# A change to a kernel

A Trainium2 kernel in raw Bass. Each change is traced through the code before it is run; then its result is given, and at the end why.

## The inputs

From the reference program:

~~~python
D_MODEL = 1024
BATCH = 1
SEQ = 256
DEPTH = 1
HEAD_DIM = 64
SB_HEADS = 4
DSA_HEADS = 4
NSA_HEADS = 4
BRANCH_WIDTH = 4 * HEAD_DIM
IDX_HEADS = 4
IDX_DIM = 64
DSA_TOPK = 256
CMP_LEN = 32
CMP_STRIDE = 16
CMP_HIDDEN = 128
SEL_LEN = 64
SEL_TOPN = 16
WINDOW = 512
N_MEM = 256
MEM_HEADS = 4
MEM_HEAD_DIM = 64
D_FF = ((8 * D_MODEL + 3 * 256 - 1) // (3 * 256)) * 256
Q_BLOCK = 128
ROPE_THETA = 10000.0
RMS_EPS = 1e-6
FORCED_SCORE = 1e4
IN_SPLITS = (
    ('q_a', SB_HEADS * HEAD_DIM), ('k_a', SB_HEADS * HEAD_DIM), ('v_a', SB_HEADS * HEAD_DIM),
    ('q_b', DSA_HEADS * HEAD_DIM), ('k_b', HEAD_DIM), ('v_b', HEAD_DIM),
    ('q_idx', IDX_HEADS * IDX_DIM), ('k_idx', IDX_DIM), ('w_idx', IDX_HEADS),
    ('q_c', NSA_HEADS * HEAD_DIM), ('k_cmp', HEAD_DIM), ('v_cmp', HEAD_DIM),
    ('k_sel', HEAD_DIM), ('v_sel', HEAD_DIM), ('k_win', HEAD_DIM), ('v_win', HEAD_DIM),
    ('g_c', NSA_HEADS * 3),
    ('g_merge', 3 * D_MODEL),
)
FOX_HEADS = 8
def setup_inputs(seed=0):
    out = dict(first_inputs(seed))
    for name, value in second_inputs(seed + 1).items():
        if name != "x":
            out[name + "_2"] = value
    return out
def setup_inputs(seed=0):
    import zlib
    import numpy as np
    out = dict(_drawn_inputs(seed))
    spreads = {}
    factors = {'cmp_pos_k': 8.0,
     'cmp_pos_v': 3.814,
     'norm_mem_q': 8.0,
     'norm_mem_kv': 6.516,
     'q_norm_gain_2': 8.0,
     'k_norm_gain_2': 8.0,
     'fox_out_gain_2': 8.0,
     'ret_out_gain_2': 8.0}
    for name, (base, spread) in spreads.items():
        noise = np.random.default_rng([zlib.crc32(name.encode()), seed]).standard_normal(out[name].shape)
        drawn = base * np.exp(spread * noise) if base else spread * noise
        out[name] = __import__('jax').numpy.asarray(drawn.astype(out[name].dtype))
    for name, factor in factors.items():
        out[name] = (out[name] * factor).astype(out[name].dtype)
    return out
~~~

## The kernel

This version passes the check below. Parts that the changes do not touch are left out, as marked.

~~~python
from contextlib import ExitStack
import numpy as np
import concourse.bass as bass
from concourse import mybir
F32 = mybir.dt.float32
F32R = mybir.dt.float32r
ALU = mybir.AluOpType
ACT = mybir.ActivationFunctionType
X = mybir.AxisListType.X
P = 128
T = 256
NT = T // P
D = 1024
KD = D // P
# ... lines 15 to 22 left out
NC = (T - CMP_LEN) // CMP_STRIDE + 1
W_COLS = 256
ROWS = 256
BLOCK = KD * W_COLS
RAW, SPLIT = 4, 3
D_FF = 2816
FH, RH, RD = 8, 4, 128
AUG = HD + 2
# ... lines 31 to 36 stand in the diff
                    cos2=128, sin2=128, nsin2=128, cmpneg=2 * NC, cmp01=2 * NC, decay=RH * 2 * P)
CONST_AT = dict(zip(CONST_WIDTHS, np.cumsum([0] + list(CONST_WIDTHS.values())).tolist()))
# ... lines 39 to 71 left out
def plan():
# ... lines 73 to 83 left out
    where = {b: s for s, b in enumerate(blocks)}
    table, raw, split_to = [], [], [0]
    def add(*step):
        table.append(step)
    def split(upto):
        while split_to[0] <= min(upto, len(blocks) - 1):
            s = split_to[0]
            add("round", s)
            add("residue", s)
            raw.append(("split", s))
            split_to[0] += 1
# ... lines 95 to 100 left out
    def block(*b, evac_now=True, ahead=True, hidden_first=False, between=None):
        s = where[b]
        split(s)
        if between:
            add("block", s, 0)
            steps(between)
            add("block", s, 1)
        else:
            add("block", s)
        if hidden and hidden_first:
            add("hidden", hidden.pop(0))
        if ahead:
            split(s + 2)
        if hidden and not hidden_first:
            add("hidden", hidden.pop(0))
        if evac_now and b[0] not in ("up", "out", "mem_o", "ffn_out", "out2", "mlp_out"):
            evac(s)
    def steps(some):
        for step in some:
            if step[0] == "split":
                split(where[step[1:]])
            else:
                if step[0] == "cmp_product" and step[2] == 0:
                    raw.append(("cmp_w1", step[1]))
                add(*step)
                if step[0] == "pv" and step[1] in UNIT_ENDS:
                    add("o_group", UNIT_ENDS[step[1]])
# ... lines 128 to 193 left out
    add("stick", 0), add("stick", 1)
    add("rope1", 1)
    block("proj", 6)
# ... lines 197 to 219 stand in the diff
    block("gate", 9, between=[("pv", 8), ("pv", 9)])
    steps([("turn_p", 10), ("turn_p", 11), ("scores", 0), ("scores", 1)])
    block("gate", 10, between=[("pv", 10), ("pv", 11)])
# ... lines 223 to 232 stand in the diff
    add("merge", 1, 2), add("merge", 1, 3)
    block("up", 1, ahead=False)
# ... lines 235 to 262 left out
    evac(where["mem_v",])
    for u in range(12, 16):
# ... lines 265 to 273 stand in the diff
    table = parts["ffn"] = []
    block("ffn_in", 0, evac_now=False, ahead=False)
    sum_squares(3)
# ... lines 277 to 284 stand in the diff
        block("ffn_in", 2 * i)
# ... lines 286 to 301 left out
    after = {0: [], 1: [("rope2", 0)], 2: [("diag", 4)], 3: [("rstd_row", 4), ("rope2", 1)],
# ... lines 303 to 339 stand in the diff
    evac(where["mlp_in", 1])
    for i in range(2, 16):
        block("mlp_in", i, evac_now=False)
# ... lines 343 to 395 left out
    up = np.reshape(w["w_up"][0], (-1, D))
    of = dict(
        proj=lambda j: columns(w["w_in"][0], 256 * j, min(256, PROJ - 256 * j)),
        gate=lambda j: columns(w["w_in"][0], GM + 256 * j),
        mem_k=lambda j: columns(w["w_mem_kv"][0], 0), mem_v=lambda j: columns(w["w_mem_kv"][0], 256),
        mem_q=lambda j: columns(w["w_mem_q"][0], 0), mem_o=lambda j: whole_rows(w["w_mem_o"][0], 0),
        up=lambda j: whole_rows(up, j), out=lambda j: whole_rows(w["w_out"][0], j), ffn_in=ffn_in,
        ffn_out=lambda j: whole_rows(w["w_ffn_out"][0], j),
        proj2=lambda j: columns(w["w_in_2"][0], *PROJ2_BLOCKS[j]),
        out2=lambda j: whole_rows(w["w_out_2"][0], j), mlp_in=lambda j: columns(w["w_mlp_in_2"][0], 256 * j),
        mlp_out=lambda j: whole_rows(w["w_mlp_out_2"][0], j), ada=lambda j: columns(w["w_ada_2"][0], 256 * j),
        cmp_w1=lambda j: w["cmp_w1_v" if j else "cmp_w1_k"][0].reshape(16, P, P).transpose(1, 0, 2).reshape(P, -1))
    stream = np.zeros((len(raw_order), P, BLOCK), np.float32)
# ... lines 409 to 413 left out
def two_blocks_kernel(nc, d, stream, consts_dram, out_dram):
    parts, blocks, where, raw_order = plan()
    table = [step for part in parts.values() for step in part]
    with ExitStack() as ctx:
        names = {}
        def sb(stack, name, shape, dt=F32):
            return stack.enter_context(nc.sbuf_tensor("sb_" + name, shape, dt))
        def sem(name):
            if name not in names:
                names[name] = ctx.enter_context(nc.semaphore(name))
            return names[name]
        raw = sb(ctx, "raw", [P, RAW, BLOCK])
# ... lines 426 to 430 left out
        u_hi_x = sb(ctx, "u_hi", [P, KD, T + 2], F32R)
        u_lo_x = sb(ctx, "u_lo", [P, KD, T + 2], F32R)
        u_hi, u_lo = u_hi_x[:, :, 0:T], u_lo_x[:, :, 0:T]
# ... lines 434 to 437 left out
        masked = sb(ctx, "masked", [P, 2, 512])
        prob = sb(ctx, "prob", [P, 2, 512])
        prob_t = sb(ctx, "prob_t", [P, 2, 512])
        const = sb(ctx, "const", [P, DECAY_AT])
        mod = sb(ctx, "mod", [P, 48])
# ... lines 443 to 454 left out
        def scope(stack, *specs):
            return [sb(stack, *s) for s in specs]
# ... lines 457 to 460 left out
        proj, = scope(first, ("proj", [P, NT, PROJ]))
        s = ExitStack()
        mem_t, mem_t_hi, mem_t_lo, turned_hi, turned_lo = scope(s, ("mem_t", [P, KD, T]), ("mem_t_hi", [P, KD, T], F32R),
                                          ("mem_t_lo", [P, KD, T], F32R), ("turned_hi", [P, 2, T], F32R),
# ... lines 465 to 476 stand in the diff
        ff = ExitStack()
        hid_hi, hid_lo, hid, act_out, shift_hi, shift_lo = scope(
# ... lines 479 to 485 left out
        ret_t, fox_t, proj2, gains, logit, soft, logit_t, fstat, decays = scope(
            second, ("ret_t", [P, 2 * RH, T]), ("fox_t", [P, 2 * FH, T]), ("proj2", [P, NT, PROJ2]),
            ("gains", [P, 2 * HD + FH + 1024]), ("logit", [P, NT, FH]), ("soft", [P, NT, FH]), ("logit_t", [FH, T]),
            ("fstat", [P, 5, NT * FH]), ("decays", [P, RH * 2 * P]))
# ... lines 490 to 493 left out
        raw_loaded = [sem(f"raw{r}_loaded") for r in range(RAW)]
# ... lines 495 to 497 left out
        ident = cst("ident")
# ... lines 499 to 508 left out
        fox_rows = [fox_out[:, t, 0:512] for t in range(NT)]
        ret_rows = [proj2[:, t, RK:RK + 512] for t in range(NT)]
# ... lines 511 to 534 left out
        def wait_filled(eng, key):
            b, n, _ = lease[key]
            eng.wait_ge(filled[b], n)
            return banks[b]
        def free(ins, key):
            return ins.then_inc(freed[lease[key][0]], 1)
        def wait_evacuated(eng, key):
            b, _, n = lease[key]
            eng.wait_ge(freed[b], n)
# ... lines 544 to 550 left out
        def run(engine_steps):
            for step in table:
                if step[0] in engine_steps:
                    engine_steps[step[0]](*step[1:])
# ... lines 555 to 559 left out
        def u_of(n):
            return (mem_t_hi, mem_t_lo) if n == 1 else (u_hi, u_lo)
        def prob_of(u):
# ... lines 563 to 568 stand in the diff
        @block.tensor
        def _(pe):
            def claim(key, bank):
                if bank in POOL:
                    turn_of[bank] ^= 1
                    bank = POOL[bank][turn_of[bank]]
                if uses[bank]:
                    pe.wait_ge(freed[bank], uses[bank])
                uses[bank] += 1
                lease[key] = (bank, fills[bank] + 1, uses[bank])
                stay_warm(banks[bank], IDLE.get(key, 0))
                return banks[bank]
# ... lines 581 to 583 left out
            def fill(ins, key):
                b = lease[key][0]
                fills[b] += 1
                ins.then_inc(filled[b], 1)
# ... lines 588 to 593 left out
            def product(out, terms):
                n = len(terms)
                for i, (a_hi, a_lo, b_hi, b_lo) in enumerate(terms):
                    nc.tensor.matmul(out, a_hi, b_hi, start=(i == 0), stop=False)
                    nc.tensor.matmul(out, a_hi, b_lo, start=False, stop=False)
                    last = nc.tensor.matmul(out, a_lo, b_hi, start=False, stop=(i == n - 1))
                return last
# ... lines 601 to 607 left out
            def weights(s):
                if s >= 2:
                    pe.wait_ge(sem("lo_ready"), s)
                w = blocks[s]
                return shaped(hi[:, s % SPLIT, :], w, s), shaped(lo[:, s % SPLIT, :], w, s)
# ... lines 613 to 644 left out
            def accumulate(s, cut, group, x_hi, x_lo, k0, first, last_one):
                w_hi, w_lo = weights(s)
# ... lines 647 to 662 left out
            def take(s, cut=None):
                kind, j = blocks[s][0], blocks[s][-1]
                key = ("block", s)
                if kind == "proj2" and PROJ2_BLOCKS[j][0] == FF:
# ... lines 667 to 672 stand in the diff
                    bank = j if kind == "proj" and j < 4 else j + 1 if kind == "proj2" and j < 3 else "stream"
# ... lines 674 to 691 left out
                else:
# ... lines 693 to 697 left out
                    elif kind == "out2":
                        wait_evacuated(pe, ("turn_mixed", j))
                        part = mixed[:, int(j < 2)]
                        args = (part[:, 0], part[:, 1], 2 * (j % 2), j == 2, j == 1)
                    elif kind == "mem_o":
                        claim((kind, 0), 0)
                        wait_evacuated(pe, ("turn_o", 3))
# ... lines 705 to 814 left out
            def rstd_row(n):
# ... lines 816 to 819 left out
            def turn_qk(i):
                ps = claim(("turn_qk", i), "turn")
                kind = TURNS[i][0]
                if kind in ("QA", "KA"):
                    wait_evacuated(pe, ("block", where["proj", 0 if kind == "QA" else 1]))
# ... lines 825 to 828 left out
                for m in range(2):
                    for t in range(NT):
                        out = ps[:, m * T + t * P:m * T + t * P + P]
                        if kind in at:
                            last = nc.tensor.transpose(out, proj[:, t, at[kind] + m * P:at[kind] + m * P + P], ident)
                        else:
# ... lines 835 to 840 stand in the diff
                    wait_evacuated(pe, ("turn_qk", 0))
                    wait_evacuated(pe, ("turn_qk", 1))
# ... lines 843 to 845 left out
                fill(nc.tensor.matmul(ps[:, T:T + P], k[:, P:T], q[:, P:T], start=True, stop=True), ("stick", hd))
            def suffix(hd):
# ... lines 848 to 850 left out
                nc.tensor.matmul(ps[:, T:T + P], cst("suffix"), l[:, T:T + P], start=True, stop=True)
                nc.tensor.matmul(ps[:, 0:P], cst("suffix"), l[:, 0:P], start=True, stop=True)
                nc.tensor.matmul(ps[:, P:T], cst("suffix"), l[:, P:T], start=True, stop=False)
                fill(nc.tensor.matmul(ps[:, P:T], ones[:, :], l[:, T:T + P], start=False, stop=True), ("suffix", hd))
            def pv_stick(hd):
                pe.wait_ge(sem("exp_done"), hd + 1)
                if hd == 0:
                    claim(("o", 0), O_BANK[0])
                    wait_evacuated(pe, ("block", where["proj", 2]))
# ... lines 860 to 866 left out
            def index(t):
                n = P * (t + 1)
                for i in range(2):
                    ps = claim(("index", t, i), "score")
                    if t == 0 and i == 0:
                        wait_evacuated(pe, ("turn_qk", 4))
# ... lines 873 to 898 left out
            def cmp_kv():
                pe.wait_ge(sem("cmp_hid_ready"), 1)
                pe.wait_ge(sem("w2_loaded"), 16 * 3)
                ps = claim(("cmp_kv",), "turn")
                nc.tensor.matmul(ps[:, 0:NC], w2k[:, :, :].rearrange("p a b -> p (a b)"), hid_k[:, :],
                                 start=True, stop=True)
                fill(nc.tensor.matmul(ps[:, HD:2 * HD], hid_v[:, :, :].rearrange("p a b -> p (a b)"), w2v[:, :],
                                      start=True, stop=True), ("cmp_kv",))
# ... lines 907 to 1027 left out
            def forget_sum():
                ps = claim(("forget_sum",), "turn")
                pe.wait_ge(sem("log_f_ready"), 1)
                nc.tensor.matmul(ps[:, 0:FH], cst("prefix"), soft[:, 0, :], start=True, stop=True)
                nc.tensor.matmul(ps[:, FH:2 * FH], cst("prefix"), soft[:, 1, :], start=True, stop=False)
                fill(nc.tensor.matmul(ps[:, FH:2 * FH], ones[:, :], soft[:, 0, :], start=False, stop=True),
                     ("forget_sum",))
# ... lines 1035 to 1052 left out
            def ret_scores(hd):
                if hd == 0:
                    for i in range(4):
                        wait_evacuated(pe, ("turn_ret", i))
# ... lines 1057 to 1061 left out
            def ret_pv(hd):
                wait_evacuated(pe, ("ret_scores", hd))
# ... lines 1064 to 1073 left out
            def turn_mixed(c):
                ps = claim(("turn_mixed", c), "turn")
                pe.wait_ge(sem("mix_done"), NT if c >= 2 else 2 * NT)
                for k in range(2):
                    for t in range(NT):
                        f = (2 * (c % 2) + k) * P
# ... lines 1080 to 1086 stand in the diff
                     turn_fox=turn_fox, turn_ret=turn_ret, ret_scores=ret_scores, ret_pv=ret_pv,
                     turn_mixed=turn_mixed))
        @block.scalar
        def _(act):
# ... lines 1091 to 1095 left out
            def first_round(c):
                n = slice(512 * c, 512 * c + 512)
                act.wait_ge(sem(f"first{c}_loaded"), 16)
                nc.scalar.copy(hi[:, 0, n], raw[:, 0, n]).then_inc(sem("first_hi"), 1)
            def round_half(i):
                n = slice(BLOCK // 2 * i, BLOCK // 2 * (i + 1))
                act.wait_ge(sem(f"half{i}_loaded"), 16)
                nc.scalar.copy(hi[:, 1, n], raw[:, 1, n]).then_inc(sem("hi_ready" if i else "half_hi"), 1)
            def round_block(s):
# ... lines 1105 to 1108 left out
                nc.scalar.copy(hi[:, s % SPLIT, 0:n], x[:, 0:n]).then_inc(sem("hi_ready"), 1)
            def by_rstd(dst, both, n, key):
                act.wait_ge(sem("rstd_ready"), RSTD_ORDER[n] + 1)
                for t in range(NT):
                    last = nc.scalar.activation(dst[:, t, :], both[:, t, :], ACT.Copy, scale=rstd[:, n, t:t + 1])
                free(last, key)
            def evac(s):
# ... lines 1116 to 1121 left out
                    nc.scalar.activation(g, g, ACT.Tanh, scale=0.5).then_inc(sem("gate_ready"), 1)
# ... lines 1123 to 1125 left out
                if kind == "ffn_in":
# ... lines 1127 to 1129 left out
                    nc.scalar.activation(act_out[:, j % 2, 0:T], masked[:, j % 2, 0:T], ACT.Silu) \
                        .then_inc(sem("silu_ready"), 1)
# ... lines 1132 to 1138 stand in the diff
                elif kind == "proj2" and PROJ2_BLOCKS[j][0] == FF:
                    free(nc.scalar.copy(logit_t[:, :], ps[0:FH, 0:T]), key)
# ... lines 1141 to 1155 left out
            def u_split(n, c):
# ... lines 1157 to 1164 left out
                for k in (2 * c, 2 * c + 1):
                    nc.scalar.activation(u_of(n)[0][:, k, :], source_of(n)[:, k, :], ACT.Copy, scale=gain_col(n, k)) \
                        .then_inc(sem(f"u{n}_hi" if n < 5 else f"raw{n}_hi"), 1)
            def shift(i):
# ... lines 1169 to 1175 left out
            def evac_raw(n):
                if n == 5:
                    ps = wait_filled(act, ("shift", 5))
                    free(nc.scalar.copy(before_relu[:, 0:T], ps[:, 0:T]), ("shift", 5))
                else:
                    wait_evacuated(act, ("shift", 6))
# ... lines 1182 to 1190 left out
            def rstd_row(n):
                ps = wait_filled(act, ("rstd_row", n))
                free(nc.scalar.copy(rstd_bc[:, ROW_SLOT[n], :], ps[:, 0:T]), ("rstd_row", n))
            def c_act_():
# ... lines 1195 to 1200 stand in the diff
                    for r in (0, HD):
                        last = nc.scalar.copy(qk_t[r:r + HD, 2 * i:2 * i + 2, :],
# ... lines 1203 to 1207 left out
            def stick(hd):
# ... lines 1209 to 1219 left out
            def suffix(hd):
                act.wait_ge(sem("stick_summed"), hd + 1)
# ... lines 1222 to 1228 stand in the diff
                act.wait_ge(sem("cmp_poly_ready"), i + 1)
                nc.scalar.activation(hid_t[:, i, 0:NC], hid_t[:, i, 0:NC], ACT.Tanh,
                                     scale=float(np.sqrt(2 / np.pi))).then_inc(sem("cmp_tanh_ready"), 1)
            def cmp_kv():
                ps = wait_filled(act, ("cmp_kv",))
                nc.scalar.copy(kc_t[:, :], ps[:, 0:NC])
                free(nc.scalar.copy(vc[:, :], ps[:, HD:2 * HD]), ("cmp_kv",))
# ... lines 1236 to 1239 left out
            def turn_cmp_p():
                ps = wait_filled(act, ("turn_cmp_p",))
                free(nc.scalar.copy(cmp_in[:, 1, :], ps[:, 0:T]), ("turn_cmp_p",))
            def scores(u):
# ... lines 1244 to 1249 left out
                if kind == "mem":
                    src, by = wait_filled(act, ("scores", u)), mem_scale[:, t:t + 1]
# ... lines 1252 to 1256 left out
            def turn_p(u):
                kind, t, _ = UNITS[u]
                n, q = 2 * P * (NT if kind == "mem" else t + 1), EXP_ORDER[u]
                ps = wait_filled(act, ("turn_p", u))
# ... lines 1261 to 1265 left out
            def turn_to(dst, key):
                ps = wait_filled(act, key)
                nc.scalar.copy(dst, ps[:, :].rearrange("p (m n) -> p m n", m=2)).then_inc(sem("turn_hi"), 1)
            def turn_o(c):
                turn_to((turned_hi[:, :, :], u_hi[:, 2:4, :], u_hi[:, 4:6, :], mem_t_hi[:, 0:2, :])[c], ("turn_o", c))
            def turn_mixed(c):
# ... lines 1272 to 1278 left out
            def forget():
                wait_evacuated(act, ("forget",))
# ... lines 1281 to 1283 left out
            def turn_fox(i):
                ps = wait_filled(act, ("turn_fox", i))
                free(nc.scalar.copy(fox_t[0:AUG, 2 * i:2 * i + 2, :],
                                    ps[0:AUG, :].rearrange("p (m n) -> p m n", m=2)), ("turn_fox", i))
            def turn_ret(i):
# ... lines 1289 to 1307 stand in the diff
            def link(ins):
# ... lines 1309 to 1316 left out
            def rstd_of(n):
                for m in ((5, 4) if n == 5 else (n,)):
                    wait_evacuated(pool, ("ssq_cols", n))
                    nc.gpsimd.tensor_tensor(rstd[:, m, :], mean_square[:, m, :], mhalf[:, 0:NT], ALU.pow) \
                        .then_inc(sem("rstd_ready"), 1)
            def merge(i, c):
# ... lines 1323 to 1329 stand in the diff
                pool.wait_ge(sem("head_squares"), i + 1)
                inverse_root(fstat[:, i, 0:n], fstat[:, i, 0:n], RD if i == 2 else HD).then_inc(sem("head_rstd"), 1)
            run(dict(rstd=rstd_of, merge=merge, fox_square=head_stat, mix=lambda part, t: head_stat(2 + part + t)))
        @block.vector
        def _(dve):
# ... lines 1335 to 1345 left out
            def first_residue(c):
                n = slice(512 * c, 512 * c + 512)
                dve.wait_ge(sem("first_hi"), c + 1)
                tt(lo[:, 0, n], raw[:, 0, n], f32(hi[:, 0, n]), ALU.subtract).then_inc(sem("first_lo"), 1)
# ... lines 1350 to 1507 left out
            def turn_o(c):
                up = (turned_hi[:, :, :], u_hi[:, 2:4, :], u_hi[:, 4:6, :], mem_t_hi[:, 0:2, :])[c]
                dst = (turned_lo[:, :, :], u_lo[:, 2:4, :], u_lo[:, 4:6, :], mem_t_lo[:, 0:2, :])[c]
                turn_to(up, dst, ("turn_o", c))
            def turn_mixed(c):
                part, two = mixed[:, int(c < 2)], slice(2 * (c % 2), 2 * (c % 2) + 2)
# ... lines 1514 to 1522 left out
            def rope(x, a, b, cos, sin, nsin):
# ... lines 1524 to 1527 left out
                link(tt(b[:, :, 1, :], x[:, :, 0, :], sin.unsqueeze(1).broadcast_to(half), ALU.mult))
# ... lines 1529 to 1535 stand in the diff
                    else:
                        x = proj[:, t, c0:c0 + heads * HD].rearrange("p (h c) -> p h c", h=heads)
# ... lines 1538 to 1546 left out
            def stick(hd):
                b = hd % 2
                ps = wait_filled(dve, ("stick", hd))
# ... lines 1550 to 1555 left out
                wait_evacuated(dve, ("stick", hd))
# ... lines 1557 to 1561 left out
            def suffix(hd):
                b = hd % 2
                ps = wait_filled(dve, ("suffix", hd))
# ... lines 1565 to 1585 left out
            def topk(t, part):
# ... lines 1587 to 1595 left out
            def turn_cmp(i):
# ... lines 1597 to 1607 left out
            def cmp_hidden(i):
# ... lines 1609 to 1613 left out
                link(ts(x[:, 0:NC], x[:, 0:NC], x[:, NC:NC + 1], None, ALU.add))
# ... lines 1615 to 1621 stand in the diff
                ts(hid_k[:, :], hid_t[:, 0, 0:NC], 0.5, None, ALU.mult)
                ts(hid_v[:, :, 0:NC], hid_t[:, 1, 0:NC].unsqueeze(1).broadcast_to([P, 4, NC]), 0.5, None,
                   ALU.mult).then_inc(sem("cmp_hid_ready"), 1)
# ... lines 1625 to 1640 left out
            def turn_cmp_p():
# ... lines 1642 to 1644 left out
                for t in range(NT):
                    mask = cst("cmp01")[:, t * NC:t * NC + NC].unsqueeze(1).broadcast_to([P, 4, NC])
                    dst = p[:, t * P:t * P + P].rearrange("p (h n) -> p h n", h=4)[:, :, 0:NC]
# ... lines 1648 to 1682 left out
            def o_group(g):
# ... lines 1684 to 1699 left out
                elif g in (3, 4):
# ... lines 1701 to 1709 left out
                    dst = o_rows[:, t, 512:768].rearrange("p (h c) -> p h c", h=4)
                    link(tt(dst, dst, x[:, :, 0, :], ALU.add))
                    tt(dst, dst, x[:, :, 1, :], ALU.add).then_inc(sem("branch_c_done"), 1)
                    dve.wait_ge(sem("branch_c_done"), t + 1)
                elif g in (2, 5):
# ... lines 1715 to 1719 left out
                    for t in range(NT):
                        dst = o_rows[:, t, 256:512] if g == 2 else o_mem[:, t, :]
# ... lines 1722 to 1725 left out
                elif g in (6, 7):
                    t = g - 6
                    if t == 0:
                        for c in range(8):
                            wait_evacuated(dve, ("turn_fox", c))
# ... lines 1731 to 1736 left out
            def merge(i, c):
                j = UP_ORDER[i]
                key = ("up", j, c)
# ... lines 1740 to 1754 stand in the diff
                    if c == 3:
# ... lines 1756 to 1762 left out
            def residual(i, c):
# ... lines 1764 to 1772 left out
                for m in range(2):
                    k = 2 * c + m
                    gate = mod[:, 24 * (i - 3) + 16 + k:24 * (i - 3) + 17 + k]
                    last = stt(h[:, k, :], x[:, m, :], gate, h[:, k, :], ALU.mult, ALU.add)
                free(last, key)
            def final_norm():
                wait_evacuated(dve, ("rstd_row", 4))
# ... lines 1780 to 1815 left out
            def fox_square(s):
# ... lines 1817 to 1821 left out
            def fox_norm(s):
# ... lines 1823 to 1829 left out
                for t in range(NT):
                    x = proj2[:, t, (FQ, FK)[s]:(FQ, FK)[s] + 512].rearrange("p (h c) -> p h c", c=HD)
                    dst = aug[:, t, s, :, 0:HD]
# ... lines 1833 to 1835 left out
            def forget():
                key = ("forget",)
                ps = wait_filled(dve, key)
                dve.wait_ge(sem("gains_loaded"), 16 * 5)
# ... lines 1840 to 1851 stand in the diff
                nc.vector.tensor_copy(aug[:, :, 0, :, HD + 1], x)
                free(ts(aug[:, :, 1, :, HD], x, -1.0, None, ALU.mult), key)
                wait_evacuated(dve, key)
                nc.vector.engine_nop().then_inc(sem("aug_ready"), 1)
            def rope2(s):
# ... lines 1857 to 1866 left out
            def ret_scores(hd):
# ... lines 1868 to 1875 left out
            def mix(part, t):
                if part == 0:
                    for i in range(NT):
                        wait_evacuated(dve, ("o", 8 + i))
                        squares(ret_rows[i], proj2[:, i, FQ:FQ + 512], fstat[:, 2, RH * i:RH * i + RH], RD, i == 1)
# ... lines 1881 to 1897 stand in the diff
                    th = proj2[:, t, RQ:RQ + 512]
                    link(stt(th, th, 1.0, proj2[:, t, RG:RG + 512], ALU.add, ALU.mult))
                    last = tt(x, x, th, ALU.mult)
                last.then_inc(sem("mix_done"), 1)
            run({"first_round": first_residue, "round_half": half_residue, "residue": residue, "evac": evac, "scale": scale, "hidden": hidden, "u_split": u_split,
# ... lines 1903 to 1914 stand in the diff
                sp.dma_start(dst, src).then_inc(sem(signal) if isinstance(signal, str) else signal, 16)
# ... lines 1916 to 1924 left out
            for i, what in enumerate(raw_order):
                if i >= RAW:
# ... lines 1927 to 1933 left out
                    else:
                        wait_filled(sp, ("cmp_hidden", before[1]))
# ... lines 1936 to 1943 left out
                if b == ("out", 2):
                    sp.wait_ge(sem("branch_merged"), 4)
# ... lines 1946 to 1977 left out
    stream = nc.dram_tensor("in_stream", arrays["in_stream"].shape, F32, kind="ExternalInput").ap()
# ... lines 1979 to 1984 left out
~~~

## The check

Each version is built for the chip and then run in the instruction-level simulator with its race detector on. The run must end, and the outputs must be finite and agree with the reference within bounds. A version can fail by a data race, a semaphore race, a deadlock, NaN or inf, wrong values, a read of memory that it has not written, or a refusal by the build. The simulator fills memory that was never written with NaN and refuses most reads of bytes that still belong to an earlier tile. The race detector takes semaphore waits and drains, with what follows from them, as order. Queue order serves between TensorE's matmuls and transposes, except in the row-tile case below; on another engine it does not order a compute instruction's write after an earlier compute instruction's read, whatever the distance. It also counts as data races, when nothing orders them, two engines on one PSUM bank and 32-partition quadrant, reads included; two matmuls from different row tiles of one tiling mode into one bank and quadrant; and two Pool instructions in which different Q7 cores both read or both write the same 16 partitions, the cores being counted from each operand's start partition. A wait on an engine's compute instruction covers its earlier compute instructions. Most reads of SBUF or PSUM bytes last written under another tensor's name are refused, padding included.

## Change 1, to the kernel above

~~~diff
--- before.py
+++ after.py
@@ -31,6 +31,7 @@
 QA, KA, VA, QB, KB, VB, QI, KI, WI, QC, KCMP, VCMP, KSEL, VSEL, KWIN, VWIN, GC, GM = np.cumsum(
     [0, 256, 256, 256, 256, 64, 64, 256, 64, 4, 256, 64, 64, 64, 64, 64, 64, 12]).tolist()
 PROJ = GM
+TAIL = PROJ - 8 * 256
 FQ, FK, FV, FOG, FF, RQ, RK, RV, RG = np.cumsum([0, 512, 512, 512, 512, 8, 512, 512, 512]).tolist()
 PROJ2 = RG + 512
 CONST_WIDTHS = dict(ident=P, suffix=P, prefix=P, ones=P, causal=2 * P, strict=3 * P, cos1=64, sin1=64, nsin1=64,
@@ -197,23 +198,23 @@
     steps([("suffix", 0), ("rope1", 0)])
     block("proj", 7, between=[("suffix", 1)])
     steps([("pv_stick", 0), ("stick", 2)])
-    block("proj", 8, between=[("pv_stick", 1), ("stick", 3)])
-    steps([("turn_qk", 4), ("gates_c",), ("rope1", 2)])
-    block("gate", 0, between=[("suffix", 2)])
-    steps([("suffix", 3), ("turn_qk", 5), ("rope1", 3)])
-    block("gate", 1, between=[("pv_stick", 2), ("turn_cmp", 0)])
-    steps([("pv_stick", 3), ("o_group", 0), ("turn_cmp", 1)])
-    block("gate", 2, between=[("index", 0), ("turn_qk", 6)])
+    block("proj", 8)
+    steps([("pv_stick", 1), ("stick", 3)])
+    block("gate", 0, between=[("turn_qk", 4), ("turn_tail",), ("gates_c",), ("rope1", 2)])
+    steps([("suffix", 2), ("turn_qk", 5), ("rope1", 3)])
+    block("gate", 1, between=[("suffix", 3)])
+    steps([("pv_stick", 2), ("turn_cmp", 0)])
+    block("gate", 2, between=[("pv_stick", 3), ("o_group", 0), ("turn_cmp", 1), ("index", 0)])
     steps([("cmp_product", 0, 0)])
     block("gate", 3, between=[("cmp_product", 0, 1), ("cmp_hidden", 0)])
     steps([("cmp_product", 1, 0), ("topk", 0, 0)])
-    block("gate", 4, between=[("cmp_product", 1, 1), ("cmp_hidden", 1)])
+    block("gate", 4, between=[("cmp_product", 1, 1), ("cmp_hidden", 1), ("cmp_hid",)])
     steps([("index", 1), ("topk", 0, 1)])
     block("gate", 5, between=[("turn_qk", 2), ("turn_qk", 3), ("turn_o", 0)])
     steps([("scores", 4), ("scores", 5), ("cmp_kv",)])
     block("gate", 6, between=[("cmp_scores",)])
-    steps([("turn_p", 4), ("turn_p", 5), ("scores", 6), ("scores", 7), ("topk", 1, 0)])
-    block("gate", 7, between=[("pv", 4), ("pv", 5), ("turn_cmp_p",)])
+    steps([("turn_p", 4), ("turn_p", 5), ("scores", 6), ("scores", 7)])
+    block("gate", 7, between=[("pv", 4), ("pv", 5), ("turn_cmp_p",), ("turn_qk", 6), ("topk", 1, 0)])
     steps([("turn_p", 6), ("turn_p", 7), ("scores", 8), ("scores", 9)])
     block("gate", 8, between=[("cmp_pv",), ("o_group", 1)])
     steps([("pv", 6), ("pv", 7), ("turn_p", 8), ("turn_p", 9), ("scores", 10), ("scores", 11), ("topk", 1, 1)])
@@ -223,10 +224,9 @@
     steps([("turn_p", 0), ("turn_p", 1), ("scores", 2), ("scores", 3)])
     block("gate", 11, between=[("pv", 0), ("pv", 1)])
     steps([("turn_p", 2), ("turn_p", 3)])
-    block("up", 0, between=[("pv", 2), ("pv", 3)])
+    block("up", 0, between=[("pv", 2), ("pv", 3), ("turn_o", 2)])
     for c in range(4):
         add("merge", 0, c)
-    add("turn_o", 2)
     block("up", 2, ahead=False, between=[("turn_o", 1)])
     add("merge", 1, 0), add("merge", 1, 1)
     split(where["out", 0])
@@ -265,9 +265,9 @@
         add("turn_p", u)
     for u in range(12, 16):
         add("pv", u)
-    split(where["ffn_in", 1])
     add("o_group", 5)
     add("turn_o", 3)
+    split(where["ffn_in", 1])
     block("mem_o", ahead=False)
     residual(1, 3)
     parts = {"first": table}
@@ -277,8 +277,8 @@
     split(where["ffn_in", 2])
     rstd(3)
     block("ffn_in", 1, evac_now=False, ahead=False)
+    split(where["ffn_in", 3])
     add("rstd_row", 3)
-    split(where["ffn_in", 3])
     evac(where["ffn_in", 0])
     evac(where["ffn_in", 1])
     for i in range(1, 11):
@@ -303,37 +303,38 @@
              4: [("turn_ret", 0), ("turn_ret", 1)],
              5: [("turn_ret", 2), ("turn_ret", 3), ("fox_square", 0), ("final_norm",)],
              7: [("fox_square", 1), ("fox_norm", 0)],
-             8: [("forget",), ("fox_norm", 1)], 9: [("ret_scores", 0), ("ret_scores", 1)],
+             8: [("forget",), ("fox_norm", 1)], 9: [("ret_scores", 0), ("ret_scores", 1), ("log_f",)],
              10: [("forget_sum",), ("ret_pv", 0), ("ret_pv", 1), ("ret_scores", 2), ("ret_scores", 3)],
-             11: [("ret_pv", 2), ("ret_pv", 3)] + [("turn_fox", i) for i in range(8)] + [("o_group", 8)]}
+             11: [("ret_pv", 2), ("ret_pv", 3)] + [("turn_fox", i) for i in range(8)] + [("o_group", 8)],
+             12: [("mix", 0, 0)]}
     for j in range(13):
         if j:
             block("proj2", j)
         for step in after.get(j, ()):
             add(*step)
-        if j in (4, 6, 11, 12):
+        if j in (4, 6, 10, 11):
             more_ada()
     steps([("scores", 16), ("scores", 17)])
     block("proj2", 13)
-    steps([("turn_p", 16), ("turn_p", 17), ("scores", 18), ("scores", 19)])
+    steps([("turn_p", 16), ("turn_p", 17), ("scores", 18), ("scores", 19), ("mix_scale", 0, 0)])
     block("proj2", 14, between=[("pv", 16), ("pv", 17)])
-    steps([("turn_p", 18), ("turn_p", 19), ("scores", 20), ("scores", 21), ("mix", 0, 0)])
-    block("proj2", 15, between=[("pv", 18), ("pv", 19)])
-    steps([("turn_p", 20), ("turn_p", 21), ("scores", 22), ("scores", 23), ("mix2", 0, 0), ("mix2", 0, 1)])
-    block("proj2", 16, ahead=False, between=[("pv", 20), ("pv", 21), ("turn_mixed", 2), ("turn_mixed", 3)])
-    steps([("turn_p", 22), ("turn_p", 23), ("split", "out2", 3), ("mix", 1, 0)])
-    block("out2", 2, between=[("pv", 22), ("pv", 23), ("mix", 1, 1)])
-    add("mix2", 1, 0), add("mix2", 1, 1)
-    block("out2", 3, between=[("turn_mixed", 0), ("turn_mixed", 1)])
-    block("out2", 0)
     while summed:
         add("ada_sum", summed.pop(0))
-    add("mod", 1)
-    add("shift", 1)
+    steps([("turn_p", 18), ("turn_p", 19), ("scores", 20), ("scores", 21), ("mix_scale", 0, 1), ("mix_tanh", 0),
+           ("mod", 1), ("shift", 1)])
+    block("proj2", 15, between=[("pv", 18), ("pv", 19), ("mix_gate", 0, 0)])
+    steps([("turn_p", 20), ("turn_p", 21), ("scores", 22), ("scores", 23), ("mix_gate", 0, 1), ("mix", 1, 0)])
+    block("proj2", 16, ahead=False, between=[("pv", 20), ("pv", 21), ("turn_mixed", 2), ("turn_mixed", 3)])
+    steps([("turn_p", 22), ("turn_p", 23), ("mix_tanh", 1), ("mix_scale", 1, 0), ("split", "out2", 3),
+           ("mix_gate", 1, 0)])
+    block("out2", 2, ahead=False, between=[("pv", 22), ("pv", 23), ("mix", 1, 1)])
+    steps([("mix_scale", 1, 1), ("mix_gate", 1, 1), ("split", "out2", 0)])
+    block("out2", 3, between=[("turn_mixed", 0), ("turn_mixed", 1)])
+    block("out2", 0, ahead=False)
     block("out2", 1, ahead=False)
+    split(where["mlp_in", 1])
     residual(3, 6)
     table = parts["mlp"] = []
-    split(where["mlp_in", 1])
     shifted(6, where["mlp_in", 0])
     block("mlp_in", 1, evac_now=False)
     add("hidden", where["mlp_in", 0])
@@ -465,12 +466,13 @@
                                           ("turned_lo", [P, 2, T], F32R))
         s.close()
         gates, qk_t, km_t, vm, sel_neg, cmp_in, kc_t, vc, w2k, w2v, hid_x, hid_t, hid_k, hid_v, cmp_s, cmp_m, \
-            cmp_d, gate_c, idx_w, best = scope(
+            cmp_d, gate_c, idx_w, best, tail_t = scope(
                 first, ("gates", [P, 24, T]), ("qk_t", [P, 14, T]), ("km_t", [P, 2, T]), ("vm", [P, 2, T]),
                 ("sel_neg", [P, NT, T]), ("cmp_in", [P, 2, 256]), ("kc_t", [P, NC]), ("vc", [P, HD]),
                 ("w2k", [P, 2, HD]), ("w2v", [P, HD]), ("hid_x", [P, 2, 16]), ("hid_t", [P, 2, 16]),
                 ("hid_k", [P, NC]), ("hid_v", [P, 4, 32]), ("cmp_s", [P, NT, 4, NC]), ("cmp_m", [P, 8]),
-                ("cmp_d", [P, 8]), ("gate_c", [P, NT, 4, 3]), ("idx_w", [P, NT, 4]), ("best", [P, 8]))
+                ("cmp_d", [P, 8]), ("gate_c", [P, NT, 4, 3]), ("idx_w", [P, NT, 4]), ("best", [P, 8]),
+                ("tail_t", [TAIL, T]))
         qm_t = qk_t[:, 0:2, :]
         merged = qk_t[:, 4:12, :].rearrange("p (c m) t -> p c (m t)", c=4)
         first.close()
@@ -563,6 +565,8 @@
             return masked[:, u - 14, :] if u in (14, 15) else prob[:, EXP_ORDER[u] % 2, :]
         def prob_t_of(u):
             return work[:, 512 * (u - 12):512 * (u - 11)] if u in (14, 15) else prob_t[:, EXP_ORDER[u] % 2, :]
+        def part_of(c):
+            return (masked, prob_t, prob, masked)[c // 2][:, c % 2, :]
         def source_of(n):
             return mem_t if n == 1 else h
         block = ctx.enter_context(nc.Block())
@@ -667,6 +671,11 @@
                     ps = claim(key, "stream")
                     w_hi, w_lo = weights(s)
                     last = product(ps[0:FH, 0:T], [
+                        (w_hi[:, k, :], w_lo[:, k, :], u_hi[:, k, :], u_lo[:, k, :]) for k in range(KD)])
+                elif kind == "proj" and j == 8:
+                    ps = claim(key, "stream")
+                    w_hi, w_lo = weights(s)
+                    last = product(ps[0:TAIL, 0:T], [
                         (w_hi[:, k, :], w_lo[:, k, :], u_hi[:, k, :], u_lo[:, k, :]) for k in range(KD)])
                 elif kind in ("proj", "proj2"):
                     n = 0 if kind == "proj" else 5
@@ -835,6 +844,13 @@
                             c = pair[kind][m]
                             last = nc.tensor.transpose(out[0:HD, :], proj[:, t, c:c + HD], ident)
                 fill(last, ("turn_qk", i))
+            def turn_tail():
+                ps = claim(("turn_tail",), "turn")
+                wait_evacuated(pe, ("block", where["proj", 8]))
+                for t in range(NT):
+                    last = nc.tensor.transpose(ps[:, t * TAIL:t * TAIL + TAIL], tail_t[:, t * P:t * P + P],
+                                               ident[0:TAIL, 0:TAIL])
+                fill(last, ("turn_tail",))
             def stick(hd):
                 ps = claim(("stick", hd), "score")
                 if hd == 0:
@@ -1080,7 +1096,7 @@
                         x = ret_rows[t] if c >= 2 else fox_rows[t]
                         last = nc.tensor.transpose(ps[:, k * T + t * P:k * T + t * P + P], x[:, f:f + P], ident)
                 fill(last, ("turn_mixed", c))
-            run(dict(block=take, mem_v=mem_v, raw=raw_product, ssq_cols=ssq_cols, rstd_row=rstd_row, turn_qk=turn_qk, stick=stick, suffix=suffix,
+            run(dict(block=take, mem_v=mem_v, raw=raw_product, ssq_cols=ssq_cols, rstd_row=rstd_row, turn_qk=turn_qk, turn_tail=turn_tail, stick=stick, suffix=suffix,
                      pv_stick=pv_stick, index=index, turn_cmp=turn_cmp, cmp_product=cmp_product, cmp_kv=cmp_kv,
                      cmp_scores=cmp_scores, turn_cmp_p=turn_cmp_p, cmp_pv=cmp_pv, scores=scores, turn_p=turn_p,
                      pv=pv, turn_o=turn_o, ada_sum=ada_sum, forget=forget, forget_sum=forget_sum,
@@ -1132,7 +1148,9 @@
                     return
                 ps = wait_filled(act, key)
                 both = ps[:, 0:2 * n].rearrange("p (t n) -> p t n", t=2)
-                if kind == "proj":
+                if kind == "proj" and j == 8:
+                    free(nc.scalar.copy(tail_t[:, :], ps[0:TAIL, 0:T]), key)
+                elif kind == "proj":
                     by_rstd(proj[:, :, 256 * j:256 * j + n], both, 0, key)
                 elif kind == "mem_q":
                     free(nc.scalar.copy(qm_t, both), key)
@@ -1195,6 +1213,10 @@
                 c = COL_AT["c"]
                 nc.scalar.activation(c_tanh[:, :], cols[:, c:c + KD], ACT.Tanh, scale=0.5) \
                     .then_inc(sem("c_tanh_ready"), 1)
+            def turn_tail():
+                key = ("turn_tail",)
+                ps = wait_filled(act, key)
+                by_rstd(proj[:, :, PROJ - TAIL:PROJ], ps[:, 0:NT * TAIL].rearrange("p (t n) -> p t n", t=NT), 0, key)
             def turn_qk(i):
                 ps = wait_filled(act, ("turn_qk", i))
                 if TURNS[i][0] in ("KSW", "KIB"):
@@ -1222,7 +1244,7 @@
                 nc.scalar.activation(prob[:, hd % 2, 0:3 * P], masked[:, hd % 2, 0:3 * P], ACT.Exp) \
                     .then_inc(sem("exp_done"), 1)
             def gates_c():
-                wait_evacuated(act, ("block", where["proj", 8]))
+                wait_evacuated(act, ("turn_tail",))
                 nc.scalar.activation(gate_c[:, :, :, :].rearrange("p t h g -> p t (h g)"), proj[:, :, GC:GC + 12],
                                      ACT.Tanh, scale=0.5).then_inc(sem("gate_c_tanh"), 1)
             def cmp_hidden(i):
@@ -1289,19 +1311,18 @@
                 ps = wait_filled(act, ("turn_ret", i))
                 free(nc.scalar.copy(ret_t[:, 2 * i:2 * i + 2, :], ps[:, :].rearrange("p (m n) -> p m n", m=2)),
                      ("turn_ret", i))
-            def mix(part, t):
-                if t:
-                    return
+            def mix_tanh(part):
                 src, dst = ((RG, RQ), (FOG, FOG))[part]
                 wait_evacuated(act, ("block", where["proj2", PROJ2_LAST[src]]))
                 nc.scalar.activation(proj2[:, :, dst:dst + 512], proj2[:, :, src:src + 512], ACT.Tanh, scale=0.5) \
                     .then_inc(sem("mix_tanh"), 1)
             run({"first_round": first_round, "round_half": round_half, "round": round_block, "evac": evac, "ssq": ssq, "u_split": u_split,
                  "u_norm": u_norm, "shift": shift, "evac_raw": evac_raw, "rstd_row": rstd_row, "c_act": c_act_,
-                 "turn_qk": turn_qk, "stick": stick, "suffix": suffix, "gates_c": gates_c, "cmp_hidden": cmp_hidden,
+                 "turn_qk": turn_qk, "turn_tail": turn_tail, "stick": stick, "suffix": suffix, "gates_c": gates_c,
+                 "cmp_hidden": cmp_hidden,
                  "cmp_kv": cmp_kv, "cmp_scores": cmp_scores, "turn_cmp_p": turn_cmp_p, "scores": scores,
                  "turn_p": turn_p, "turn_o": turn_o, "turn_mixed": turn_mixed, "merge": merge,
-                 "forget": forget, "turn_fox": turn_fox, "turn_ret": turn_ret, "mix": mix})
+                 "forget": forget, "turn_fox": turn_fox, "turn_ret": turn_ret, "mix_tanh": mix_tanh})
         @block.gpsimd
         def _(pool):
             chain = [0]
@@ -1323,7 +1344,7 @@
                 if i == 1:
                     dst = merged[:, c, :]
                     wait_evacuated(pool, ("up", UP_ORDER[1], c))
-                    nc.gpsimd.tensor_tensor(dst, dst, masked[:, c % 2, :], ALU.add) \
+                    nc.gpsimd.tensor_tensor(dst, dst, part_of(c), ALU.add) \
                         .then_inc(sem("branch_merged"), 1)
             def head_stat(i):
                 n = NT * FH if i < 2 else FH
@@ -1529,7 +1550,7 @@
                 return tt(x, a, b, ALU.add)
             def rope1(g):
                 c0, heads, last_block = ((QB, 5, 4), (QI, 5, 5), (QC, 5, 7), (KSEL, 2, 8))[g]
-                wait_evacuated(dve, ("block", where["proj", last_block]))
+                wait_evacuated(dve, ("turn_tail",) if last_block == 8 else ("block", where["proj", last_block]))
                 for t in range(NT):
                     if g == 3:
                         x = proj[:, t, KSEL:KSEL + 4 * HD].rearrange("p (h r) -> p h r", h=2)[:, :, 0:HD]
@@ -1615,7 +1636,7 @@
                 link(tt(y, x[:, 0:NC], x[:, 0:NC], ALU.mult))
                 link(ts(y, y, 0.044715, 1.0, ALU.mult, ALU.add))
                 tt(y, y, x[:, 0:NC], ALU.mult).then_inc(sem("cmp_poly_ready"), 1)
-            def cmp_kv():
+            def cmp_hid():
                 link(nc.vector.memset(hid_v[:, :, :], 0.0))
                 dve.wait_ge(sem("cmp_tanh_ready"), 2)
                 link(stt(hid_t[:, :, 0:NC], hid_t[:, :, 0:NC], 1.0, hid_x[:, :, 0:NC], ALU.add, ALU.mult))
@@ -1740,15 +1761,14 @@
                 ps = wait_filled(dve, key)
                 g = gates[:, 8 * j + 2 * c:8 * j + 2 * c + 2, :].rearrange("p m n -> p (m n)")
                 dst = merged[:, c, :]
-                x = dst if i == 0 else masked[:, c % 2, :]
-                if i == 1 and c >= 2:
-                    dve.wait_ge(sem("branch_merged"), c - 1)
-                if i == 2:
-                    dve.wait_ge(sem("branch_merged"), min(c + 3, 4))
+                x = (dst, part_of(c), part_of(c + 4))[i]
+                if i == 2 and c >= 2:
+                    dve.wait_ge(sem("branch_merged"), c + 1)
                 dve.wait_ge(sem("gate_ready"), 4 * j + c + 1)
                 free(stt(x, g, 1.0, ps[:, :], ALU.add, ALU.mult), key)
                 if i == 2:
                     wait_evacuated(dve, key)
+                    dve.wait_ge(sem("branch_merged"), c + 1)
                     tt(dst, dst, x, ALU.add).then_inc(sem("all_merged"), 1)
                     if c:
                         merged_residue(c - 1)
@@ -1840,12 +1860,13 @@
                 free(tt(logit[:, :, :], ps[:, 0:NT * FH].rearrange("p (t h) -> p t h", t=NT),
                         b_forget.unsqueeze(1).broadcast_to([P, NT, FH]), ALU.add), key)
                 wait_evacuated(dve, key)
-            def forget_sum():
+            def log_f():
                 dve.wait_ge(sem("soft_ready"), 1)
                 stt(soft[:, :, :], logit[:, :, :], 0.0, soft[:, :, :], ALU.min, ALU.subtract) \
                     .then_inc(sem("log_f_ready"), 1)
                 nc.vector.memset(aug[:, :, 0, :, HD], 1.0)
                 nc.vector.memset(aug[:, :, 1, :, HD + 1], 1.0)
+            def forget_sum():
                 key = ("forget_sum",)
                 ps = wait_filled(dve, key)
                 x = ps[:, 0:NT * FH].rearrange("p (t h) -> p t h", t=NT)
@@ -1881,17 +1902,19 @@
                 else:
                     wait_evacuated(dve, ("o", 6 + t))
                     squares(fox_rows[t], proj2[:, t, FK:FK + 512], fstat[:, 3 + t, 0:FH], HD)
-            def mix2(part, t):
+            def mix_scale(part, t):
                 i = 3 + t if part else 2
                 n = HD if part else RD
                 dve.wait_ge(sem("head_rstd"), i + 1)
-                dve.wait_ge(sem("mix_tanh"), 1 + part)
                 x = fox_rows[t] if part else ret_rows[t]
                 r = fstat[:, i, 0:FH] if part else fstat[:, i, RH * t:RH * t + RH]
                 heads_x = x.rearrange("p (h c) -> p h c", c=n)
                 link(tt(heads_x, heads_x, over(r, n), ALU.mult))
                 gain = out_gain[:, 0:512] if part else out_gain[:, 512:1024]
                 link(stt(x, x, 0.5 * float(np.sqrt(n)), gain, ALU.mult, ALU.mult))
+            def mix_gate(part, t):
+                dve.wait_ge(sem("mix_tanh"), 1 + part)
+                x = fox_rows[t] if part else ret_rows[t]
                 if part:
                     last = stt(x, proj2[:, t, FOG:FOG + 512], 1.0, x, ALU.add, ALU.mult)
                 else:
@@ -1903,12 +1926,12 @@
                  "ssq_sum": ssq_sum, "rstd": rstd_of, "diag": diag_of, "u_norm": u_norm, "shift": shift,
                  "evac_raw": evac_raw, "turn_o": turn_o,
                  "turn_mixed": turn_mixed, "c_act": c_act_, "rope1": rope1, "stick": stick, "suffix": suffix,
-                 "index": index, "topk": topk, "turn_cmp": turn_cmp, "cmp_hidden": cmp_hidden, "cmp_kv": cmp_kv,
+                 "index": index, "topk": topk, "turn_cmp": turn_cmp, "cmp_hidden": cmp_hidden, "cmp_hid": cmp_hid,
                  "cmp_scores": cmp_scores, "gates_c": gates_c_, "turn_cmp_p": turn_cmp_p, "scores": scores,
                  "o_group": o_group, "merge": merge, "residual": residual,
                  "final_norm": final_norm, "ada": ada, "ada_sum": ada_sum, "mod": modulation,
-                 "fox_square": fox_square, "fox_norm": fox_norm, "forget": forget, "forget_sum": forget_sum,
-                 "rope2": rope2, "ret_scores": ret_scores, "mix": mix, "mix2": mix2})
+                 "fox_square": fox_square, "fox_norm": fox_norm, "forget": forget, "log_f": log_f, "forget_sum": forget_sum,
+                 "rope2": rope2, "ret_scores": ret_scores, "mix": mix, "mix_scale": mix_scale, "mix_gate": mix_gate})
         @block.sync
         def _(sp):
             def load(dst, src, signal):
~~~

### Trace

1. Hunks in order.
- `TAIL = PROJ - 8 * 256`.
- First schedule: `proj 8` loses its `between`; `turn_tail` and `cmp_hid` are new; `turn_qk 6`, `topk 1 0` and the sticks move.
- `turn_o 2` moves into `up 0`; the splits of `ffn_in 1` and `ffn_in 3` move.
- Second schedule: `log_f` split off, `mix 0 0` after block 12, `more_ada` at 10 and 11, `mix2` cut into `mix_scale`/`mix_gate`, `mix_tanh` named, `mod 1` and `shift 1` earlier, out2 splits.
- `tail_t` [TAIL, T] at the end of scope `first`.
- `part_of`; the `take`, `turn_tail` and `evac` code; `gates_c` and `rope1` waits; `merge` waits; run dictionaries.

2. Tail arithmetic. The cumulative offsets give KSEL 1860, KWIN 1988, VWIN 2052, GC 2116, GM 2128, so PROJ = 2128 and TAIL = 80. Block 8 covers columns 2048 to 2127: four KWIN columns, VWIN and GC. `product(ps[0:TAIL, 0:T], ...)` has a stationary operand of 80 columns and a moving one of 256, giving [80, 256] fp32, 1 KiB of a 2 KiB bank. The FF block beside it has the same form with 8 rows. Shapes close.

3. Turn back. Each `nc.tensor.transpose` takes `tail_t[:, t*P:t*P+P]` [80, 128] with an 80x80 identity into [128, 80] at columns 0 and 80. ACT reads 160 columns as (t n) and writes `proj[:, :, 2048:2128]`, with rstd applied once, since the copy into `tail_t` does not scale. PE waits for `("block", where["proj", 8])`, freed by that copy. All of `tail_t` is written under its own name first. On ACT the block 8 evacuation stands before `turn_tail` in the table, and on PE the block precedes the transpose, so no cycle forms.

4. Does a reader of columns 2048 and up still wait only for the old event? `gates_c` waits `("turn_tail",)`; `rope1(3)` waits the same when `last_block == 8`, and block 7 is covered as an earlier ACT instruction. VWIN's reader in `pv` is left out. A selection or window unit goes through scores, the ACT exponent and ACT's `turn_p`, all after ACT's `turn_tail`; PE waits for the turned probabilities. Closed by that chain.

5. `tail_t` adds 1024 bytes and is last in its scope, so no other address in the scope moves. Later tenants of those bytes write long after PE's transposes, behind many PE fills. The space total cannot be formed.

6. Stick order. Old and new both run pv0, stick2, pv1, stick3, suffix2, suffix3, pv2, pv3. For prob[0], head 2's exponent follows suffix 2 on PE, which follows pv_stick 0. Head 3 on prob[1] follows pv_stick 1. Closed.

7. `turn_qk 6` now follows scores 4 to 9. Could one of those need it? The deciding list TURNS is left out. Turns 2 and 3 stand directly before scores 4, index asks for turn 4, and the DSA scores 0 come after gate 9, behind the new place. The printed lines show no earlier reader. Slots 12 and 13 of `qk_t` lie outside `merged` (4 to 11).

8. `cmp_hid` keeps its body. DVE waits `cmp_tanh_ready` 2 after `cmp_hidden 1`; PE's `cmp_kv` waits `cmp_hid_ready`. DVE has no evacuation in the old `cmp_kv`, so `("cmp_kv",)` is still freed once, by ACT.

9. `part_of` by hand. For i=1, c=0,1 write masked[0], masked[1] and c=2,3 write prob_t[0], prob_t[1]. For i=2, c=0,1 write prob[0], prob[1] and c=2,3 write masked[0], masked[1].
- prob_t: PE's pv 2 and 3 read it in `up 0`. DVE waits for the fill of up 2, later on PE; the Trainium skill's TensorE page says matmuls complete in program order. Closed.
- prob: the turns of units 2 and 3 precede the fill of up 1. Closed.
- masked[0] again at i=2, c=2: waits `branch_merged` 3, while Pool's read is increment 1. For c=3 the wait is 4, the read is 2.
- Accumulate: at c=0 DVE waits 1, the Pool write of merged[0]; at c=3 it waits 4.

10. Does ACT's next writer of prob and prob_t wait for merge 2? The memory scores are ACT's next writer of prob, from `qm_t`, made from h after the out residual. The out blocks need `all_merged`, and DVE's increment for c=3 follows all its reads and the wait of 4 on Pool. Closed.

11. `turn_o 2` in `up 0`: it writes `u_hi[:, 4:6]`, last read by gate 11, before it on PE. Its rows come from `branch_c_done`, units 4 to 11, already finished. The DVE order is o_group 2, turn_o 2, merge 0; PE issues the turn before the second half of up 0. No cycle.

12. Splits. `ffn_in 3` reuses the slot of `ffn_in 0`, finished by then. `out2` runs 2, 3, 0, 1: out2 3 is split after proj2 16, out2 0 after out2 2, out2 1 inside out2 3's ahead. Each is split before its block. Closed.

13. `log_f`: `forget` ends in `wait_evacuated`, then DVE waits `soft_ready`; the memsets touch other columns than `fox_norm`, and the later `aug_ready` covers them. Closed.

14. `mix 0 0` after block 12. Scratch FQ was read by `fox_norm 0` on DVE, where queue order does not protect the write. `log_f_ready` follows `fox_norm`, PE waits on it in `forget_sum` before `ret_pv`, and DVE waits for the ("o", 8) evacuation. Closed. `head_stat(2)` waits 3, after the two fox_square increments.

15. `mix_tanh(0)` sits before block 15, where ACT's old `mix 0 0` stood; `mix_tanh(1)` follows block 16 as before. ACT therefore does not wait for an evacuation later in its own queue. `mix_gate` gives `mix_done` 2 before turn_mixed 2, 3 and 4 before turn_mixed 0, 1. `mix 1 0` reads ("o", 6), whose units end at pv 19 in block 15. `mix_scale(1, t)` waits 4 and 5 of `head_rstd`, in Pool's order. The `link` on the last scale instruction orders the gate's read.

16. `mod 1` writes `scale1`, not `mod`, while `residual(3)` reads columns 16 to 23 of `mod`. `shift 1` now runs while `proj2` and `gains` live. Where it writes, and whether scope `ff` shares those bytes, is left out; no printed line shows a clash. All four `more_ada` calls precede `while summed`.

17. The riskiest printed access is DVE's write to prob_t and masked in `merge`, closed by the up fill and by `dve.wait_ge(sem("branch_merged"), c + 1)`. The early `shift 1` stays open on unseen lines only. No fault follows, so the forecast is a pass.

Verdict before the run: it passes the check (chance of passing: 71 in 100).

### Result

The version passed the check.

## Why change 1 passed

A near version failed with a data race:

~~~text
RaceCondition: Single-core race (core 0)
WRITE(sb_masked) without proper synchronization with prior op WRITE(sb_masked) which is DVE instruction #267, but this WRITE is only synchronized with DVE instructions through #264.
Prior Instruction I-8537 : DVE TensorScalarPtr wait:S[gate_ready]>=11 out=[dt.float32@sb_masked_set:[[1024, 128], [1, 512]]] in=[dt.float32@sb_gates_set+5120:[[6144, 128], [1, 512]], 1, dt.float32@bank2_set:[[512, 128], [1, 512]]] op0=AluOpType.add reverse0=False op1=AluOpType.mult reverse1=False apply_transpose=False is_tensor_scalar_addr=False is_scalar_tensor_tensor=True is_tensor_tensor_scan=False negate_second_output=False  update:S[bank2_freed]++1
[cut]
~~~

From that version to this one:

~~~diff
--- before.py
+++ after.py
@@ -567,5 +567,5 @@
             return work[:, 512 * (u - 12):512 * (u - 11)] if u in (14, 15) else prob_t[:, EXP_ORDER[u] % 2, :]
         def part_of(c):
-            return (prob_t, masked, prob)[c // 2][:, c % 2, :]
+            return (masked, prob_t, prob, masked)[c // 2][:, c % 2, :]
         def source_of(n):
             return mem_t if n == 1 else h
@@ -1762,5 +1762,5 @@
                 g = gates[:, 8 * j + 2 * c:8 * j + 2 * c + 2, :].rearrange("p m n -> p (m n)")
                 dst = merged[:, c, :]
-                x = (dst, part_of(c), part_of(c + 2))[i]
+                x = (dst, part_of(c), part_of(c + 4))[i]
                 if i == 2 and c >= 2:
                     dve.wait_ge(sem("branch_merged"), c + 1)
~~~

The tightest place is `merge` at i=2, where scratch already used at i=1 is written again. In the passing version `part_of(c)` gives masked[0], masked[1], prob_t[0], prob_t[1] at i=1, and `part_of(c + 4)` gives prob[0], prob[1], masked[0], masked[1] at i=2. masked[0] is therefore rewritten only at c=2, behind `if i == 2 and c >= 2:` and a wait for `branch_merged` 3. Pool reads masked[0] under increment 1, after waiting for DVE's evacuation, so write, read and rewrite are ordered. c=3 waits 4; the read is increment 2.

In the near version i=1 put c=2,3 in masked, and `part_of(c + 2)` put i=2, c=0,1 there, where the guarded wait does not apply. The message's prior write has `gate_ready` >= 11 and gates offset 5120: j=2, c=2, thus masked[0] at i=1. The later write is likely i=2, c=0, ordered only through DVE #264 while the prior is #267. Pool's read of masked[0], increment 3 there, was equally unwaited; no run reports that pair.

The rule, from the stated check and the message: queue order on DVE does not order these accesses; a semaphore wait or an explicit drain, with what follows from them, must.

On a chip. No chip run of this version is shown, and a pass in the simulator leaves that open.

The trace in hindsight. Step 9 decided it: its slots and its waits of 3 and 4 recount correctly. Step 7 is false in "now follows scores 4 to 9": the code puts `("turn_qk", 6)` inside `gate 7`, before scores 8 and 9, so it follows scores 4 to 7. It is also false in "directly before scores 4", since `("turn_o", 0)` and the second part of gate 5 lie between.

Steps 4, 7, 11, 15 and 16 rest partly on left-out lines: `pv`, `TURNS`, `UNIT_ENDS`, and the bodies of `mod` and `shift`. The pass settles, for the simulator, the doubts on `turn_qk 6` and the early `shift 1`.

To carry over. When a change rotates scratch slots between passes of a merge, list for each trip the slot's previous writer and reader and the semaphore value that covers them, and check that the wait's condition includes the first trip that reuses a slot.
